# Loading the last expert's down-projection weights in four pieces and starting its down product as the pieces arrive

A Trainium2 kernel in raw Bass, reviewed for correctness before it was run.

## The reference

~~~python
import math
import jax, jax.numpy as jnp
from jax import lax
import numpy as np
D_MODEL = 1024
BATCH = 1
SEQ = 512
DEPTH = 1
DEC_BATCH = 8
DEC_SEQ = 1
PAST_LEN = 512
PAGE_SIZE = 128
H_DIFF = 4
DH_DIFF = 64
H_DSA = 8
DH_DSA = 64
H_IDX = 8
DH_IDX = 64
TOPK_MAX = 256
N_GROUPS = 4
EXPERTS_PER_GROUP = 8
N_EXPERTS = N_GROUPS * EXPERTS_PER_GROUP
D_EXPERT = 512
TOP_K_EXPERTS = 2
ROPE_THETA = 10000.0
EPS = 1e-6
Q_BLOCK = 128
DSA_Q_BLOCK = 64
W_DIFF = H_DIFF * 2 * DH_DIFF
W_DSA = H_DSA * DH_DSA
W_IDX_Q = H_IDX * DH_IDX
SPLIT_SIZES = (W_DIFF, W_DIFF, W_DIFF, W_DSA, W_DSA, W_DSA, W_IDX_Q, DH_IDX, H_IDX, D_MODEL, D_MODEL)
P_TOTAL = 3 * W_DIFF + 3 * W_DSA + W_IDX_Q + DH_IDX + H_IDX + 2 * D_MODEL
kernel_name = 'diffattn_dsa_hiermoe_step'
def rmsnorm(x, g):
    xf = x.astype(jnp.float32)
    y = xf * lax.rsqrt(jnp.mean(xf * xf, axis=-1, keepdims=True) + EPS)
    return (y * g.astype(jnp.float32)).astype(x.dtype)
def rope(x, pos):
    half = x.shape[-1] // 2
    inv_freq = jnp.power(ROPE_THETA, -jnp.arange(half, dtype=jnp.float32) / half)
    ang = pos.astype(jnp.float32)[:, None] * inv_freq[None, :]
    cos = jnp.cos(ang)[:, None, :]
    sin = jnp.sin(ang)[:, None, :]
    xf = x.astype(jnp.float32)
    x1, x2 = xf[..., :half], xf[..., half:]
    return jnp.concatenate([x1 * cos - x2 * sin, x2 * cos + x1 * sin], axis=-1).astype(x.dtype)
def to_blocks(a, block):
    b, t = a.shape[:2]
    return jnp.moveaxis(a.reshape((b, t // block, block) + a.shape[2:]), 1, 0)
def from_blocks(a):
    a = jnp.moveaxis(a, 0, 1)
    return a.reshape((a.shape[0], a.shape[1] * a.shape[2]) + a.shape[3:])
def gather_pages(cache, page_table):
    g = cache[page_table]
    return g.reshape((g.shape[0], g.shape[1] * g.shape[2]) + g.shape[3:])
def diff_attention(q, k, v, q_pos, lam):
    s = jnp.einsum('bqhcd,bkhcd->bhcqk', q, k).astype(jnp.float32) * (DH_DIFF ** -0.5)
    causal = jnp.arange(k.shape[1])[None, :] <= q_pos[:, None]
    p = jax.nn.softmax(jnp.where(causal, s, -jnp.inf), axis=-1)
    a = p[:, :, 0] - lam * p[:, :, 1]
    return jnp.einsum('bhqk,bkhe->bqhe', a.astype(v.dtype), v)
def dsa_attention(q, k, v, q_idx, k_idx, w_idx, q_pos, k_sel):
    causal = jnp.arange(k.shape[1])[None, :] <= q_pos[:, None]
    dots = jnp.einsum('bqhd,bkd->bqhk', q_idx, k_idx).astype(jnp.float32) * (DH_IDX ** -0.5)
    score = jnp.einsum('bqhk,bqh->bqk', jax.nn.relu(dots), w_idx.astype(jnp.float32))
    score = jnp.where(causal[None], score, -jnp.inf)
    _, idx = lax.top_k(score, k_sel)
    valid = idx <= q_pos[None, :, None]
    k_g = jax.vmap(lambda rows, ii: rows[ii])(k, idx)
    v_g = jax.vmap(lambda rows, ii: rows[ii])(v, idx)
    s = jnp.einsum('bqhd,bqkhd->bhqk', q, k_g).astype(jnp.float32) * (DH_DSA ** -0.5)
    p = jax.nn.softmax(jnp.where(valid[:, None], s, -jnp.inf), axis=-1)
    return jnp.einsum('bhqk,bqkhd->bqhd', p.astype(v.dtype), v_g)
def token_mixing(x, pos, past, lam_init, k_sel, q_block, dsa_block,
                 g_mix, w_in, g_q_diff, g_k_diff, lam_q1, lam_k1, lam_q2, lam_k2, g_subln,
                 g_q_dsa, g_k_dsa, w_o_diff, w_o_dsa, w_out):
    b, t, _ = x.shape
    h = rmsnorm(x, g_mix)
    proj = h @ w_in
    points = np.cumsum(SPLIT_SIZES)[:-1].tolist()
    (q_d, k_d, v_d, q_s, k_s, v_s, q_i, k_i, w_i, gt_d, gt_s) = jnp.split(proj, points, axis=-1)
    q_d = rope(rmsnorm(q_d.reshape(b, t, 2 * H_DIFF, DH_DIFF), g_q_diff), pos).reshape(b, t, H_DIFF, 2, DH_DIFF)
    k_d = rope(rmsnorm(k_d.reshape(b, t, 2 * H_DIFF, DH_DIFF), g_k_diff), pos).reshape(b, t, H_DIFF, 2, DH_DIFF)
    v_d = v_d.reshape(b, t, H_DIFF, 2 * DH_DIFF)
    q_s = rope(rmsnorm(q_s.reshape(b, t, H_DSA, DH_DSA), g_q_dsa), pos)
    k_s = rope(rmsnorm(k_s.reshape(b, t, H_DSA, DH_DSA), g_k_dsa), pos)
    v_s = v_s.reshape(b, t, H_DSA, DH_DSA)
    q_i = rope(q_i.reshape(b, t, H_IDX, DH_IDX), pos)
    k_i = rope(k_i[:, :, None, :], pos)[:, :, 0]
    w_i = w_i * (H_IDX ** -0.5)
    rows = (k_d, v_d, k_s, v_s, k_i)
    if past is None:
        kd_all, vd_all, ks_all, vs_all, ki_all = rows
    else:
        kd_all = jnp.concatenate([past[0], k_d.astype(past[0].dtype)], axis=1)
        vd_all = jnp.concatenate([past[1], v_d.astype(past[1].dtype)], axis=1)
        ks_all = jnp.concatenate([past[2], k_s.astype(past[2].dtype)], axis=1)
        vs_all = jnp.concatenate([past[3], v_s.astype(past[3].dtype)], axis=1)
        ki_all = jnp.concatenate([past[4], k_i.astype(past[4].dtype)], axis=1)
    f32 = jnp.float32
    lam = (jnp.exp(jnp.sum(lam_q1.astype(f32) * lam_k1.astype(f32)))
           - jnp.exp(jnp.sum(lam_q2.astype(f32) * lam_k2.astype(f32))) + lam_init)
    if q_block is None:
        o_d = diff_attention(q_d, kd_all, vd_all, pos, lam)
        o_s = dsa_attention(q_s, ks_all, vs_all, q_i, ki_all, w_i, pos, k_sel)
    else:
        o_d = from_blocks(lax.map(
            lambda a: diff_attention(a[0], kd_all, vd_all, a[1], lam),
            (to_blocks(q_d, q_block), pos.reshape(-1, q_block))))
        o_s = from_blocks(lax.map(
            lambda a: dsa_attention(a[0], ks_all, vs_all, a[1], ki_all, a[2], a[3], k_sel),
            (to_blocks(q_s, dsa_block), to_blocks(q_i, dsa_block), to_blocks(w_i, dsa_block),
             pos.reshape(-1, dsa_block))))
    o_d = rmsnorm(o_d, g_subln) * (1.0 - lam_init)
    y_d = o_d.reshape(b, t, W_DIFF) @ w_o_diff
    y_s = o_s.reshape(b, t, W_DSA) @ w_o_dsa
    merged = jax.nn.sigmoid(gt_d) * y_d + jax.nn.sigmoid(gt_s) * y_s
    return x + merged @ w_out, rows
def hier_moe(x, g_ffn, w_group, w_router, w_gate, w_up, w_down):
    b, t, d = x.shape
    h = rmsnorm(x, g_ffn).reshape(b * t, d)
    g_logits = jnp.dot(h, w_group).astype(jnp.float32)
    g_prob = jax.nn.softmax(g_logits, axis=-1)
    g_sel = jnp.argmax(g_logits, axis=-1)
    g_w = jnp.take_along_axis(g_prob, g_sel[:, None], axis=-1)
    e_logits = jnp.dot(h, w_router).astype(jnp.float32).reshape(-1, N_GROUPS, EXPERTS_PER_GROUP)
    e_in_group = jnp.take_along_axis(e_logits, g_sel[:, None, None], axis=1)[:, 0]
    top_val, top_idx = lax.top_k(e_in_group, TOP_K_EXPERTS)
    top_w = jax.nn.softmax(top_val, axis=-1) * g_w
    expert_id = g_sel[:, None] * EXPERTS_PER_GROUP + top_idx
    combine = jnp.einsum('nk,nke->en', top_w,
                         jax.nn.one_hot(expert_id, N_EXPERTS, dtype=jnp.float32)).astype(h.dtype)
    def add_expert(acc, params):
        wg, wu, wd, c = params
        act = jax.nn.silu(h @ wg) * (h @ wu)
        return acc + (act @ wd) * c[:, None], None
    out, _ = lax.scan(add_expert, jnp.zeros_like(h), (w_gate, w_up, w_down, combine))
    return out.reshape(b, t, d)
def setup_inputs(seed: int = 0) -> dict:
    key = jax.random.key(seed)
    ks = jax.random.split(key, 32)
    n_pages = PAST_LEN // PAGE_SIZE
    n_used = DEC_BATCH * n_pages
    n_pool = n_used + max(1, n_used // 4)
    page_table = jax.random.permutation(ks[0], n_pool)[:n_used].reshape(DEC_BATCH, n_pages).astype(jnp.int32)
    def normal(k, shape, scale=1.0):
        return scale * jax.random.normal(k, shape, jnp.float32)
    def gain(k, shape):
        return 1.0 + 0.02 * jax.random.normal(k, shape, jnp.float32)
    return {
        'x_prompt': normal(ks[1], (BATCH, SEQ, D_MODEL)),
        'x_sample': normal(ks[2], (DEC_BATCH, DEC_SEQ, D_MODEL)),
        'cache_diff_k': normal(ks[3], (DEPTH, n_pool, PAGE_SIZE, H_DIFF, 2, DH_DIFF)),
        'cache_diff_v': normal(ks[4], (DEPTH, n_pool, PAGE_SIZE, H_DIFF, 2 * DH_DIFF)),
        'cache_dsa_k': normal(ks[5], (DEPTH, n_pool, PAGE_SIZE, H_DSA, DH_DSA)),
        'cache_dsa_v': normal(ks[6], (DEPTH, n_pool, PAGE_SIZE, H_DSA, DH_DSA)),
        'cache_idx_k': normal(ks[7], (DEPTH, n_pool, PAGE_SIZE, DH_IDX)),
        'page_table': page_table,
        'g_mix': gain(ks[8], (DEPTH, D_MODEL)),
        'w_in': normal(ks[9], (DEPTH, D_MODEL, P_TOTAL), D_MODEL ** -0.5),
        'g_q_diff': gain(ks[10], (DEPTH, DH_DIFF)),
        'g_k_diff': gain(ks[11], (DEPTH, DH_DIFF)),
        'lam_q1': normal(ks[12], (DEPTH, DH_DIFF), 0.1),
        'lam_k1': normal(ks[13], (DEPTH, DH_DIFF), 0.1),
        'lam_q2': normal(ks[14], (DEPTH, DH_DIFF), 0.1),
        'lam_k2': normal(ks[15], (DEPTH, DH_DIFF), 0.1),
        'g_subln': gain(ks[16], (DEPTH, 2 * DH_DIFF)),
        'g_q_dsa': gain(ks[17], (DEPTH, DH_DSA)),
        'g_k_dsa': gain(ks[18], (DEPTH, DH_DSA)),
        'w_o_diff': normal(ks[19], (DEPTH, W_DIFF, D_MODEL), W_DIFF ** -0.5),
        'w_o_dsa': normal(ks[20], (DEPTH, W_DSA, D_MODEL), W_DSA ** -0.5),
        'w_out': normal(ks[21], (DEPTH, D_MODEL, D_MODEL), D_MODEL ** -0.5),
        'g_ffn': gain(ks[22], (DEPTH, D_MODEL)),
        'w_group': normal(ks[23], (DEPTH, D_MODEL, N_GROUPS), D_MODEL ** -0.5),
        'w_router': normal(ks[24], (DEPTH, D_MODEL, N_EXPERTS), D_MODEL ** -0.5),
        'w_gate': normal(ks[25], (DEPTH, N_EXPERTS, D_MODEL, D_EXPERT), D_MODEL ** -0.5),
        'w_up': normal(ks[26], (DEPTH, N_EXPERTS, D_MODEL, D_EXPERT), D_MODEL ** -0.5),
        'w_down': normal(ks[27], (DEPTH, N_EXPERTS, D_EXPERT, D_MODEL), D_EXPERT ** -0.5),
    }
def reference(x_prompt, x_sample, cache_diff_k, cache_diff_v, cache_dsa_k, cache_dsa_v, cache_idx_k,
              page_table, g_mix, w_in, g_q_diff, g_k_diff, lam_q1, lam_k1, lam_q2, lam_k2, g_subln,
              g_q_dsa, g_k_dsa, w_o_diff, w_o_dsa, w_out, g_ffn, w_group, w_router, w_gate, w_up, w_down):
    seq = x_prompt.shape[1]
    dec_seq = x_sample.shape[1]
    past_len = page_table.shape[1] * cache_diff_k.shape[2]
    pos_p = jnp.arange(seq, dtype=jnp.int32)
    pos_s = past_len + jnp.arange(dec_seq, dtype=jnp.int32)
    k_sel_p = min(TOPK_MAX, seq // 4)
    k_sel_s = min(TOPK_MAX, (past_len + dec_seq) // 4)
    y_p, y_s = x_prompt, x_sample
    rows_p, rows_s = [], []
    for l in range(DEPTH):
        lam_init = 0.8 - 0.6 * math.exp(-0.3 * l)
        mix_params = (g_mix[l], w_in[l], g_q_diff[l], g_k_diff[l], lam_q1[l], lam_k1[l], lam_q2[l], lam_k2[l],
                      g_subln[l], g_q_dsa[l], g_k_dsa[l], w_o_diff[l], w_o_dsa[l], w_out[l])
        moe_params = (g_ffn[l], w_group[l], w_router[l], w_gate[l], w_up[l], w_down[l])
        past = (gather_pages(cache_diff_k[l], page_table), gather_pages(cache_diff_v[l], page_table),
                gather_pages(cache_dsa_k[l], page_table), gather_pages(cache_dsa_v[l], page_table),
                gather_pages(cache_idx_k[l], page_table))
        y_p, r_p = token_mixing(y_p, pos_p, None, lam_init, k_sel_p, Q_BLOCK, DSA_Q_BLOCK, *mix_params)
        y_p = y_p + hier_moe(y_p, *moe_params)
        y_s, r_s = token_mixing(y_s, pos_s, past, lam_init, k_sel_s, None, None, *mix_params)
        y_s = y_s + hier_moe(y_s, *moe_params)
        rows_p.append(r_p)
        rows_s.append(r_s)
    new_diff_k_p = jnp.stack([r[0] for r in rows_p])
    new_diff_v_p = jnp.stack([r[1] for r in rows_p])
    new_dsa_k_p = jnp.stack([r[2] for r in rows_p])
    new_dsa_v_p = jnp.stack([r[3] for r in rows_p])
    new_idx_k_p = jnp.stack([r[4] for r in rows_p])
    new_diff_k_s = jnp.stack([r[0] for r in rows_s])
    new_diff_v_s = jnp.stack([r[1] for r in rows_s])
    new_dsa_k_s = jnp.stack([r[2] for r in rows_s])
    new_dsa_v_s = jnp.stack([r[3] for r in rows_s])
    new_idx_k_s = jnp.stack([r[4] for r in rows_s])
    return (y_p, y_s, new_diff_k_p, new_diff_v_p, new_dsa_k_p, new_dsa_v_p, new_idx_k_p,
            new_diff_k_s, new_diff_v_s, new_dsa_k_s, new_dsa_v_s, new_idx_k_s)
_drawn_inputs = setup_inputs
def setup_inputs(seed=0):
    import zlib
    import numpy as np
    out = dict(_drawn_inputs(seed))
    spreads = {}
    factors = {'g_k_diff': 2.704, 'lam_q2': 20.354, 'g_q_dsa': 8.0, 'g_k_dsa': 2.853, 'g_subln': 3.162}
    for name, (base, spread) in spreads.items():
        noise = np.random.default_rng([zlib.crc32(name.encode()), seed]).standard_normal(out[name].shape)
        drawn = base * np.exp(spread * noise) if base else spread * noise
        out[name] = __import__('jax').numpy.asarray(drawn.astype(out[name].dtype))
    for name, factor in factors.items():
        out[name] = (out[name] * factor).astype(out[name].dtype)
    return out
~~~

## The kernel before

This version passed the check below.

Parts that the change does not touch are left out, as marked.

~~~python
import concourse.bass as bass
from concourse import mybir
from contextlib import ExitStack
import numpy as np
F32, I32 = mybir.dt.float32, mybir.dt.int32
ALU = mybir.AluOpType
ACT = mybir.ActivationFunctionType
AX = mybir.AxisListType
D = 1024
KD = D // 128
SEQ, NS = 512, 8
NT = SEQ // 128
TILES = NT + 1
TOK = SEQ + NS
ROWS = [128] * NT + [NS]
H, DH = 8, 64
W = H * DH
NB = W // 128
PAGE, NPAGE = 128, 4
PAST = PAGE * NPAGE
TOPK = 128
P_TOTAL = 7 * W + DH + H + 2 * D
OFF = dict(qd=0, kd=W, vd=2 * W, qs=3 * W, ks=4 * W, vs=5 * W, qi=6 * W, kw=7 * W,
           gd=7 * W + DH + H, gs=7 * W + DH + H + D)
NG, EG = 4, 8
NE = NG * EG
DE = 512
CAP = 64
NX = 2 * TOK // CAP
NBLK = NE + NX
NO_ROW = 65536.0
DEPTH = (4, 4, 3)
FIRST = 3
EPS = 1e-6
LAM_INIT = 0.2
MASKED, TAKEN = -2.0e38, -3.0e38
C_ID, C_LT, C_ONE, C_CM = 0, 128, 256, 384
C_E, C_ET, C_HM, C_IOTA, C_TOK, C_THR, C_MH, C_PAR = 896, 960, 968, 976, 1040, 1045, 1061, 1069
C_DH, C_DB, C_SB, C_END = 1070, 1074, 1082, 1086
# ... lines 40 to 76 left out
ORDER = ["qi", "kw", "ks", "qs", "vs", "kd", "qd", "vd"]
UNITS = [(k, i) for k in ORDER for i in range(TILES)]
NORMED = ("ks", "qs", "kd", "qd")
TURNED = ("qi", "kw") + NORMED
STORED = ("kw", "ks", "kd", "vs", "vd")
WIDTH = {k: W for k in ORDER} | {"kw": DH + H}
NEXT_COLUMNS = [(OFF[k], WIDTH[k]) for k in ORDER] + [(OFF["gd"], W), (OFF["gd"] + W, W)]
# ... lines 84 to 103 left out
def normalise_inputs(nc, io, s):
    with ExitStack() as ctx:
        sq = ctx.enter_context(nc.sbuf_tensor("n_sq", [128, D], F32))
        ms = ctx.enter_context(nc.sbuf_tensor("n_ms", [128, TILES], F32))
        rs = ctx.enter_context(nc.sbuf_tensor("n_rs", [128, TILES], F32))
        xn = ctx.enter_context(nc.sbuf_tensor("n_xn", [128, 2, D], F32))
        tp = ctx.enter_context(nc.psum_tensor("n_tp", [128, 2, 4, 128], F32))
        sem = lambda n: s.first_sems.append(nc.alloc_semaphore("n_" + n)) or s.first_sems[-1]
# ... lines 112 to 172 left out
IDX_FROM = 12
IDX_STEPS = [(t, h) for t in range(1, NT) for h in range(H)]
TK_ROUNDS = TOPK // 8
KEPT_PAGES = 3
PAIRS = NS // 2
def project(nc, io, s):
    U = len(UNITS)
    with ExitStack() as ctx:
        sb = lambda n, sh, dt=F32: ctx.enter_context(nc.sbuf_tensor("p_" + n, sh, dt))
        ps = lambda n, sh: ctx.enter_context(nc.psum_tensor("p_" + n, sh, F32))
        sem = lambda n: s.next_sems.append(nc.alloc_semaphore("p_" + n)) or s.next_sems[-1]
# ... lines 184 to 197 left out
        relu_s = sb("relu_s", [64, PAST + 1])
        wcol, wtmp, ew = sb("wcol", [64, 1]), sb("wtmp", [64, H]), sb("ew", [64, NS])
        z = [ps(f"z{n}", [128, W]) for n in range(3)]
        tp = [ps(f"tp{n}", [128, W]) for n in range(2)]
# ... lines 202 to 214 left out
        SAMPLE_AT = IDX_FROM
        X_SAMPLE = PAIRS + 3
# ... lines 217 to 271 left out
        def _(pe):
            nt = ne = 0
            def turn(u):
                nonlocal nt
                if u < 0 or not is_turned(UNITS[u]):
                    return
                k, i = UNITS[u]
# ... lines 279 to 299 left out
            for u in range(U + 2):
# ... lines 301 to 343 left out
                if u == SAMPLE_AT + 1:
                    pe.wait_ge(samp, 3)
                    bank = take_bank()
                    nc.tensor.matmul(bank[0:NS, :], ew[:], relu_s[:, 0:PAST], start=True, stop=True).then_inc(x_ready, 1)
                    bank = take_bank()
                    nc.tensor.matmul(bank[0:NS, 0:1], ew[:], relu_s[:, PAST:PAST + 1], start=True, stop=True).then_inc(x_ready, 1)
        @block.scalar
        def _(act):
            ns = nt = nx = nz = 0
            for u in range(U + 2):
# ... lines 354 to 372 left out
                if v >= 0 and is_turned(UNITS[v]):
# ... lines 374 to 384 left out
                    else:
                        dst = (qiT if k == "qi" else s.T[k])[:, :, 128 * i:128 * i + p]
                        ins = nc.scalar.copy(dst, bank[:, 0:NB * p].rearrange("f (j t) -> f j t", j=NB))
                    if not (k == "qi" and i == NT):
                        ins.then_inc(turn_out, 1)
                    else:
# ... lines 391 to 429 left out
        def _(dve):
# ... lines 431 to 509 left out
            for u in range(U):
# ... lines 511 to 538 left out
                if u == SAMPLE_AT:
# ... lines 540 to 542 left out
                    link(nc.vector.tensor_reduce(wcol[:], wtmp[:], AX.X, ALU.add))
                    link(nc.vector.tensor_scalar(ew[:], s.c[0:64, C_ET:C_HM], wcol[:], None, ALU.mult))
                    dve.sem_inc(samp, 1)
                    dve.sem_inc(x_free, 1)
# ... lines 547 to 558 left out
KQV = dict(d=("qd", "kd", "vd"), s=("qs", "ks", "vs"))
A_UNITS = [(t, kind, h) for t in range(NT) for kind in "ds" for h in range(H)]
JOBS = [(t, kind, h if kind == "s" else h // 2, n) for n, (t, kind, h) in enumerate(A_UNITS) if kind == "s" or h % 2]
JOB_OF = {n: next(q for q, j in enumerate(JOBS) if j[3] >= n) for n in range(len(A_UNITS))}
LAG = 3
STEPS = len(A_UNITS) + LAG + 1
PASSES = [(k, c) for k in range(2) for c in range(2)]
GATES = [(q, i) for q in range(len(PASSES)) for i in range(TILES)]
GATE_PARTS = [(u, j) for u, (q, i) in enumerate(GATES) for j in range(KD if i < NT else 1)]
GATE_FROM, GATE_RATE = 1, 2
# ... lines 569 to 571 left out
GATE_DONE = [next(n for n in range(STEPS + 1) if (u, KD - 1 if i < NT else 0) in gate_parts(n)) for u, (q, i) in enumerate(GATES)]
SQUARES_OF_TILE = [max(n for n, (t, kind, h) in enumerate(A_UNITS) if (t, kind) == (tile, "d")) for tile in range(NT)]
KEYS = [(k, b, n) for k in "ds" for b in range(NS) for n in range(NPAGE)]
KEY_FROM, KEY_PLACES = 3, 4
CACHE = dict(kd="cache_diff_k", ks="cache_dsa_k", vd="cache_diff_v", vs="cache_dsa_v")
def attend_prompt(nc, io, s):
    UN, JN = len(A_UNITS), len(JOBS)
    with ExitStack() as ctx:
        sb = lambda n, sh, dt=F32: ctx.enter_context(nc.sbuf_tensor("a_" + n, sh, dt))
        ps = lambda n, sh: ctx.enter_context(nc.psum_tensor("a_" + n, sh, F32))
        sem = lambda n: ctx.enter_context(nc.semaphore("a_" + n))
# ... lines 583 to 588 left out
        S = [ps(f"S{n}", [128, W]) for n in range(2)]
        T = [ps(f"T{n}", [128, W]) for n in range(2)]
        O = [ps(f"O{n}", [128, W]) for n in range(2)]
        G = [ps(f"G{n}", [128, W]) for n in range(2)]
# ... lines 593 to 862 left out
SLOTS_A = len(PASSES) * NT
RING = 3
PRODUCTS = [(q, i) for q in range(2) for i in range(NT)] + [(q, i) for i in range(NT) for q in range(2, 4)]
PRODUCTS += [(q, NT) for q in range(4)]
PLACES = 8
VALUES_AT = {}
# ... lines 869 to 871 left out
SOFTMAX_AT = {1: "d", 6: "s"}
OD_AT = 7
PAGES = [(c, b, n) for _sl in range(SLOTS_A) for c, bs in (VALUES_AT.get(_sl, ("", [])),) for b in bs for n in range(NPAGE)]
OUT_TILES = [0, 1, NT, 2, 3]
HW = DE // 2
EXTRA_AT = NE - 3
EXPERT_WEIGHTS = ("w_gate", "w_up", "w_down")
LATER = [(FIRST, 1)]
for _e in range(FIRST + 1, NE):
    LATER += [(_e, 0), (_e, 1), (_e - 1, 2)] if _e < NE - 1 else [(_e - 1, 2), (_e, 0), (_e, 1), (_e, 2)]
def load_expert(eng, io, s, e, n):
    r = e % DEPTH[n]
    for b, part in s.ew[n][r]:
        eng.dma_start(part, s.expert(io[EXPERT_WEIGHTS[n]], e, n)[:, b:b + part.shape[1], :]).then_inc(s.ew_in[n][r], 16)
def weights_in(s, e, n):
    return s.ew_in[n][e % DEPTH[n]], 16 * len(s.ew[n][e % DEPTH[n]]) * (e // DEPTH[n] + 1)
def weight_row(s, n, r, b):
    return next(part[:, b - first] for first, part in s.ew[n][r] if first <= b < first + part.shape[1])
def merge(nc, io, s):
    R = NS * H
    with ExitStack() as ctx:
        sb = lambda n, sh, dt=F32: ctx.enter_context(nc.sbuf_tensor("g_" + n, sh, dt))
        ps = lambda n, sh: ctx.enter_context(nc.psum_tensor("g_" + n, sh, F32))
        sem = lambda n: ctx.enter_context(nc.semaphore("g_" + n))
# ... lines 896 to 900 left out
        B = [ps(f"B{n}", [128, W]) for n in range(2)]
# ... lines 902 to 912 left out
        S = [S0, P]
# ... lines 914 to 946 left out
        def _(sp):
# ... lines 948 to 959 left out
            for e in range(2):
                for n in range(3):
                    load_expert(sp, io, s, e, n)
            sp.wait_ge(turned, 2 * TILES)
            load_expert(sp, io, s, 2, 0)
            sp.wait_ge(summed, 2 * TILES - 1)
            load_expert(sp, io, s, 2, 1)
            sp.wait_ge(summed, 2 * TILES)
            load_expert(sp, io, s, 2, 2)
            sp.wait_ge(s.x_stored, 16 * TILES)
            sp.wait_ge(s.h_stored, 16 * TILES)
            load_expert(sp, io, s, FIRST, 0)
        @block.gpsimd
        def _(pool):
# ... lines 974 to 1283 left out
        def _(dve):
# ... lines 1285 to 1378 left out
            def decide(i):
# ... lines 1380 to 1382 left out
                LG = ring[2][0:p, 64 * (a % 2):64 * (a % 2) + NG]
                LE = ring[2][0:p, 64 * (a % 2) + NG:64 * (a % 2) + NG + NE]
# ... lines 1385 to 1402 left out
            def place(i):
# ... lines 1404 to 1408 left out
                RK = ring[2][0:p, 128 + 32 * (a % 2):160 + 32 * (a % 2)]
# ... lines 1410 to 1412 left out
                v.tensor_scalar(Wk[0:p, 0], oh, s.c[0:p, C_TOK + i:C_TOK + i + 1], None, ALU.mult).then_inc(tab_in, 1)
            def share(i):
                a, p = order(i), ROWS[i]
                oh, rank, wt = s.oh[0:p, i], s.rank[0:p, i], s.wt[0:p, i]
                v.tensor_tensor(Rk[0:p, :, 1, :], bcast(iota(CAP)[0:p], 2, 1), bcast(rank, CAP, 2), ALU.is_equal)
                dve.wait_ge(weighed, 2 * a + 2)
                link(v.tensor_scalar(gden[0:p], dl[0:p], 1.0, gs[0:p], ALU.add, ALU.mult))
                link(v.reciprocal(wt[:, 0:1], gden[0:p]))
                link(v.tensor_tensor(wt[:, 1:2], wt[:, 0:1], dl[0:p], ALU.mult))
                for k in range(2):
                    last = v.tensor_scalar(Wk[0:p, 1, k], oh[:, k, :], wt[:, k:k + 1], None, ALU.mult)
                last.then_inc(shares_in, 1)
                link(v.tensor_tensor(s.Cpre[0:p], s.Cpre[0:p], C[0:p], ALU.add))
            dve.wait_ge(sel_up, 1)
            link(v.tensor_copy(selb[:, 0:PAST], P[0:R, :]))
            link(v.tensor_copy(selb[:, PAST:PAST + 1], O[0:R, 0:1]))
            dve.sem_inc(sel_read, 1)
            for i, k in enumerate("ds"):
                link(v.tensor_tensor(prod[0:NS, :], s.row["q" + k], s.row["k" + k], ALU.mult))
                link(v.tensor_reduce(nk[:, i, :], prod[0:NS, :].rearrange("p (h d) -> p h d", h=H), AX.X, ALU.add))
            dve.sem_inc(nk_ready, 1)
            link(v.memset(s.oh[:], 0.0))
            link(v.memset(s.rank[:], 0.0))
            link(v.memset(s.wt[:], 0.0))
            link(v.memset(s.Cpre[:], 0.0))
            jb = lambda ap: ap.rearrange("p (j b) -> p j b", j=NB)
            for sl in range(SLOTS_A):
                if sl - 1 in SOFTMAX_AT:
                    largest(SOFTMAX_AT[sl - 1])
                if sl == OD_AT:
                    own_heads(0)
                if sl == OD_AT + 1:
                    dve.wait_ge(ext_ready, 1)
                    link(v.tensor_copy(od[:], S0[:, 0:NB * NS]))
                    v.tensor_tensor(oq[:], od[:], od[:], ALU.mult).then_inc(oq_ready, 1)
                if sl == OD_AT + 3:
                    dve.wait_ge(o_sum, 1)
                    v.tensor_scalar(orr[:], S0[:, 64:64 + NB * NS], 1.0 / (2 * DH), EPS, ALU.mult, ALU.add).then_inc(orr_ready, 1)
                    own_heads(1)
                if sl == OD_AT + 4:
                    dve.wait_ge(o_rs, 1)
                    link(v.tensor_scalar(orr[:], orx[:], s.gsub[:], None, ALU.mult))
                    v.tensor_tensor(s.oT["d"][:, :, SEQ:TOK], jb(od[:]), jb(orr[:]), ALU.mult).then_inc(oT_ready, 1)
                    samples_out(0, S0[:, 128:144])
                if sl == SLOTS_A - 3:
                    own_heads(2)
                if sl == SLOTS_A - 1:
                    samples_out(1, O[:, 0:16])
                if sl - 1 in SOFTMAX_AT:
                    weigh(SOFTMAX_AT[sl - 1])
                merge_tile(sl)
                if sl == 1:
                    dve.wait_ge(nk_up, 1)
                    link(v.tensor_tensor(nkh[:], O[0:R, 16:32].rearrange("r (c h) -> r c h", c=2), bcast(s.c[0:R, C_HM:C_IOTA], 2, 1), ALU.mult))
                    link(v.tensor_reduce(snew[:], nkh[:], AX.X, ALU.add))
                    dve.sem_inc(nk_read, 1)
                if sl - 1 in SOFTMAX_AT:
                    weights_turned(SOFTMAX_AT[sl - 1])
            branches()
            add_x(0, 0)
            fold_gain()
            add_x(0, 1)
            add_x(1, 0)
            decide(0)
            add_x(1, 1)
            place(0)
            share(0)
            add_x(NT, 0)
            add_x(NT, 1)
            decide(1)
            add_x(2, 0)
            place(1)
            share(1)
            decide(NT)
            add_x(2, 1)
            place(NT)
            share(NT)
            decide(2)
            add_x(3, 0)
            place(2)
            share(2)
            add_x(3, 1)
            decide(3)
            place(3)
            dve.wait_ge(tabled, TILES)
            link(v.tensor_scalar(unfilled, TBt[0:CAP, :], 0.0, NO_ROW, ALU.is_equal, ALU.mult))
            v.scalar_tensor_tensor(s.table[:, 0:NE], TBt[0:CAP, :], -1.0, unfilled, ALU.add, ALU.add).then_inc(table_ready, 1)
            link(v.tensor_scalar(early, TBt[0:CAP, :], 1.0 + SEQ, NO_ROW, ALU.is_lt, ALU.mult))
            link(v.scalar_tensor_tensor(s.to_s[:, 0:NE], TBt[0:CAP, :], -1.0 - SEQ, early, ALU.add, ALU.add))
            share(3)
            dve.wait_ge(tabled, TILES + 1)
            v.tensor_copy(s.share[:, 0:NE], TBw)
def experts(nc, io, s):
    with ExitStack() as ctx:
        sb = lambda n, sh, dt=F32: ctx.enter_context(nc.sbuf_tensor("e_" + n, sh, dt))
        ps = lambda n, sh: ctx.enter_context(nc.psum_tensor("e_" + n, sh, F32))
        sem = lambda n: ctx.enter_context(nc.semaphore("e_" + n))
        idx = sb("idx", [CAP, 2], I32)
        xg = s.xg
        xT = sb("xT", [128, 2, KD, CAP])
        hid = sb("hid", [128, HW])
        sig = den = a = hid
        s.ew[1][FIRST].append((4, sb("up", [128, 4 * DE]).rearrange("p (j c) -> p j c", c=DE)))
        aT = sb("aT", [128, 2, 128])
        y = [sb(f"y{n}", [CAP, D]) for n in range(2)]
        TX, AT = ps("TX", [128, KD, CAP]), s.bankO[:, 0:256].rearrange("p (f t) -> p f t", f=2)
        CT, TB = s.bankO[:, 320:320 + NE], s.bankO[:, 352:352 + 2 * NX]
        spare = s.w[:, 0].rearrange("p j c -> p (j c)")
        M = 2 * TILES
        cnt, xe, Xi, Xex = (spare[:, NE * n:NE * n + NE] for n in range(4))
        X, slot, few, blk, rl = (spare[:, 128 + 10 * n:138 + 10 * n] for n in range(5))
        eid = spare[:, 180:180 + NX + 1]
        unfilled, early = spare[0:CAP, 200:200 + NX], spare[0:CAP, 216:216 + NX]
        cmp = spare[:, 256:256 + NE * NX].rearrange("p (a b) -> p a b", a=NE)
        cmpe = spare[:, 768:768 + NE * NX].rearrange("p (b e) -> p b e", b=NX)
        big = spare[:, 1280:1280 + M * NE].rearrange("p (m e) -> p m e", m=M)
        cmpb = spare[:, 1600:1600 + M * NX].rearrange("p (m b) -> p m b", m=M)
        Bk = spare[:, 1760:1760 + M * NX].rearrange("p (m b) -> p m b", m=M)
        Wk = spare[:, 1920:1920 + 2 * M * NX].rearrange("p (m x b) -> p m x b", m=M, x=2)
        Rk = spare[:, 2240:2240 + M * 2 * CAP].rearrange("p (m c) -> p m c", m=M)
        G, U, Y = ([ps(f"{k}{n}", [128, w]) for n in range(2)] for k, w in (("G", W), ("U", W), ("Y", W)))
        (x_turned, xT_out, g_done, u_done, gated, chain, a_ready, a_turned, aT_out, d_done, y_out, idx_ready, x_started, y_added, y_passed, counted, extra_chain, extra_in,
         extra_tabled, extra_ready, extra_counted) = map(sem, (
            "x_turned xT_out g_done u_done gated chain a_ready a_turned aT_out d_done y_out idx_ready x_started y_added y_passed counted extra_chain extra_in "
            "extra_tabled extra_ready extra_counted").split())
        xg_in = s.xg_in
        block = ctx.enter_context(nc.Block())
        own = lambda ap, h: ap.rearrange("p (q f) -> p q f", f=4)[:, :, 2 * h:2 * h + 2]
        pair = lambda ap: ap.rearrange("p (q f) -> p q f", f=2)
        every = lambda ap, f: ap.rearrange("p (q f) -> p f q", f=2)[:, f, :]
        uses = lambda n: len(range(0, NE, DEPTH[n]))
        def turn_rows(j):
            for b in range(KD):
                last = nc.tensor.transpose(TX[:, b, :], xg[j][:, 128 * b:128 * b + 128], s.ident[0:CAP, 0:CAP])
            return last
        def up_product(bank, j, n, r):
            for b in range(KD):
                for h in range(2):
                    last = nc.tensor.matmul(pair(bank[CAP * h:CAP * h + CAP, 0:HW]), xT[:, j, b, :], own(weight_row(s, n, r, b), h),
                                            start=b == 0, stop=b == KD - 1)
            return last
        def turn_hidden():
            for f in range(2):
                last = nc.tensor.transpose(AT[:, f, :], every(a[:], f), s.ident[:])
            return last
        def down_product(bank, r):
            for b in range(4):
                for h in range(2):
                    last = nc.tensor.matmul(bank[CAP * h:CAP * h + CAP, :], aT[:, b % 2, CAP * (b // 2):CAP * (b // 2) + CAP],
                                            weight_row(s, 2, r, b)[:, W * h:W * h + W], start=b == 0, stop=b == 3)
            return last
        def extra_blocks(eng):
            eng.wait_ge(extra_counted, 1)
            return eng.value_load(s.ctl[0:1, NX:NX + 1], min_val=0, max_val=NX)
        def extra(eng, step, n=None):
            n = extra_blocks(eng) if n is None else n
            with eng.If(n > 0):
                eng.wait_ge(extra_ready, 1)
                with eng.Fori(0, n) as b:
                    step(eng, b)
                eng.nop()
            eng.nop()
        @block.sync
        def _(sp):
            for e, n in LATER:
                if e >= DEPTH[n]:
                    sp.wait_ge((g_done, u_done, d_done)[n], e - DEPTH[n] + 1)
                load_expert(sp, io, s, e, n)
            def step(sp, b):
                e = sp.value_load(s.ctl[0:1, bass.ds(b, 1)], min_val=0, max_val=NE - 1)
                sp.wait_ge(y_out, b + NE)
                for n, wt in enumerate(EXPERT_WEIGHTS):
                    sp.dma_start(s.ew[n][0][0][1], s.expert(io[wt], e, n)).then_inc(s.ew_in[n][0], 16)
                sp.nop()
            extra(sp, step)
            sp.wait_ge(y_added, 32 * NE)
        @block.tensor
        def _(pe):
            def rows(e):
                pe.wait_ge(xg_in[e % 2], 16 * (e // 2 + 1))
                if e:
                    pe.wait_ge(xT_out, e)
                turn_rows(e % 2).then_inc(x_turned, 1)
            nc.tensor.matmul(CT, s.c[:, C_ONE:C_CM], s.Cpre[:], start=True, stop=True, skip_group_check=True).then_inc(counted, 1)
            rows(0)
            for e in range(NE):
                j = e % 2
                pe.wait_ge(xT_out, e + 1)
                if e >= 2:
                    pe.wait_ge(a_ready, e - 1)
                pe.wait_ge(*weights_in(s, e, 0))
                up_product(G[j], j, 0, e % DEPTH[0]).then_inc(g_done, 1)
                pe.wait_ge(*weights_in(s, e, 1))
                up_product(U[j], j, 1, e % DEPTH[1]).then_inc(u_done, 1)
                if e + 1 < NE:
                    rows(e + 1)
                pe.wait_ge(a_ready, e + 1)
                if e:
                    pe.wait_ge(aT_out, e)
                turn_hidden().then_inc(a_turned, 1)
                pe.wait_ge(aT_out, e + 1)
                pe.wait_ge(*weights_in(s, e, 2))
                if e >= 2:
                    pe.wait_ge(y_out, e - 1)
                down_product(Y[j], e % DEPTH[2]).then_inc(d_done, 1)
            pe.wait_ge(extra_in, 1)
            for m in range(M):
                p = ROWS[m // 2]
                last = nc.tensor.matmul(TB, Rk[0:p, m, :], Wk[0:p, m].rearrange("p x b -> p (x b)"), start=m == 0, stop=m == M - 1,
                                        skip_group_check=True)
            last.then_inc(extra_tabled, 1)
            def step(pe, b):
                pe.wait_ge(xg_in[0], b * 16 + NE * 8 + 16)
                pe.wait_ge(y_out, b + NE)
                pe.sem_inc(x_started, 1)
                turn_rows(0).then_inc(x_turned, 1)
                pe.wait_ge(xT_out, b + NE + 1)
                pe.wait_ge(s.ew_in[0][0], b * 16 + uses(0) * 16 + 16)
                up_product(G[0], 0, 0, 0).then_inc(g_done, 1)
                pe.wait_ge(s.ew_in[1][0], b * 16 + uses(1) * 16 + 16)
                up_product(U[0], 0, 1, 0).then_inc(u_done, 1)
                pe.wait_ge(a_ready, b + NE + 1)
                turn_hidden().then_inc(a_turned, 1)
                pe.wait_ge(aT_out, b + NE + 1)
                pe.wait_ge(s.ew_in[2][0], b * 16 + uses(2) * 16 + 16)
                down_product(Y[0], 0).then_inc(d_done, 1)
                pe.nop()
            extra(pe, step)
        @block.scalar
        def _(act):
            for e in range(NE):
                j = e % 2
                act.wait_ge(g_done, e + 1)
                if e:
                    act.wait_ge(a_ready, e)
                nc.scalar.activation(sig[:], G[j][:, 0:HW], ACT.Sigmoid).then_inc(gated, 1)
                act.wait_ge(d_done, e + 1)
                if e >= 2:
                    act.wait_ge(y_added, 32 * (e - 1))
                for h in range(2):
                    last = nc.scalar.activation(y[j][:, W * h:W * h + W], Y[j][CAP * h:CAP * h + CAP, :], ACT.Copy,
                                                scale=s.share[CAP * h:CAP * h + CAP, e:e + 1])
                last.then_inc(y_out, 1)
            def step(act, b):
                act.wait_ge(g_done, b + NE + 1)
                nc.scalar.activation(sig[:], G[0][:, 0:HW], ACT.Sigmoid).then_inc(gated, 1)
                act.wait_ge(d_done, b + NE + 1)
                act.wait_ge(y_added, b * 32 + NE * 32)
                for h in range(2):
                    last = nc.scalar.activation(y[0][:, W * h:W * h + W], Y[0][CAP * h:CAP * h + CAP, :], ACT.Copy,
                                                scale=s.share[CAP * h:CAP * h + CAP, bass.ds(b + NE, 1)])
                last.then_inc(y_out, 1)
                act.nop()
            extra(act, step)
        @block.vector
        def _(dve):
            v = nc.vector
            def spread(e):
                dve.wait_ge(x_turned, e + 1)
                if e >= 2:
                    dve.wait_ge(u_done, e - 1)
                v.tensor_tensor(xT[:, e % 2], TX[:], bcast(s.gffn[:], CAP, 2), ALU.mult).then_inc(xT_out, 1)
            link = Chain(dve, extra_chain)
            iota = lambda n: s.c[:, C_IOTA:C_IOTA + n]
            oh, rank = s.oh[:].rearrange("p t k e -> p (t k) e"), s.rank[:].rearrange("p t k -> p (t k)")
            wt = s.wt[:].rearrange("p t k -> p (t k)")
            def blocks_of_experts():
                dve.wait_ge(g_done, NE - DEPTH[0] + 1)
                dve.wait_ge(counted, 1)
                link(v.tensor_copy(cnt, CT))
                link(v.tensor_tensor(cmp, bcast(cnt, NX, 2), bcast(s.c[:, C_THR:C_MH], NE, 1), ALU.is_gt))
                link(v.tensor_reduce(xe, cmp, AX.X, ALU.add))
                link(v.tensor_tensor_scan(Xi, s.c[:, C_ONE:C_ONE + NE], xe, 0.0, ALU.mult, ALU.add))
                link(v.tensor_tensor(Xex, Xi, xe, ALU.subtract))
                link(v.tensor_tensor(cmpe, bcast(Xi, NX, 1), bcast(iota(NX), NE, 2), ALU.is_le))
                link(v.tensor_reduce(eid[:, 0:NX], cmpe, AX.X, ALU.add))
                link(v.tensor_scalar(eid[:, 0:NX], eid[:, 0:NX], float(NE - 1), None, ALU.min))
                link(v.tensor_copy(eid[:, NX:NX + 1], Xi[:, NE - 1:NE]))
                v.tensor_copy(s.ctl[:], eid[0:1, :]).then_inc(extra_counted, 1)
            def slots_of_blocks():
                link(v.tensor_tensor(big, oh, bcast(Xex, M, 1), ALU.mult))
                link(v.tensor_reduce(X, big, AX.X, ALU.add))
                link(v.tensor_scalar(X, X, -1.0, float(CAP), ALU.add, ALU.mult))
                link(v.tensor_tensor(slot, X, rank, ALU.add))
                link(v.tensor_scalar(few, rank, float(CAP), -1.0e6, ALU.is_lt, ALU.mult))
                link(v.tensor_tensor(slot, slot, few, ALU.add))
                link(v.tensor_tensor(cmpb, bcast(slot, NX, 2), bcast(s.c[:, C_THR:C_MH], M, 1), ALU.is_ge))
                link(v.tensor_reduce(blk, cmpb, AX.X, ALU.add))
                link(v.tensor_scalar(rl, blk, -float(CAP), None, ALU.mult))
                link(v.tensor_tensor(rl, rl, slot, ALU.add))
            def tables_of_blocks():
                for h in range(2):
                    v.tensor_tensor(Rk[:, :, CAP * h:CAP * h + CAP], bcast(iota(CAP), M, 1), bcast(rl, CAP, 2), ALU.is_equal)
                link(v.tensor_tensor(Bk, bcast(iota(NX), M, 1), bcast(blk, NX, 2), ALU.is_equal))
                for k in range(2):
                    own = lambda ap: ap.rearrange("p (t k) b -> p t k b", k=2)[:, :, k]
                    v.tensor_tensor(own(Wk[:, :, 0, :]), own(Bk), bcast(s.c[:, C_TOK:C_THR], NX, 2), ALU.mult)
                v.tensor_tensor(Wk[:, :, 1, :], Bk, bcast(wt, NX, 2), ALU.mult).then_inc(extra_in, 1)
            def tables_out():
                dve.wait_ge(extra_tabled, 1)
                link(v.tensor_scalar(unfilled, TB[0:CAP, 0:NX], 0.0, NO_ROW, ALU.is_equal, ALU.mult))
                link(v.scalar_tensor_tensor(s.table[:, NE:NBLK], TB[0:CAP, 0:NX], -1.0, unfilled, ALU.add, ALU.add))
                link(v.tensor_scalar(early, TB[0:CAP, 0:NX], 1.0 + SEQ, NO_ROW, ALU.is_lt, ALU.mult))
                link(v.scalar_tensor_tensor(s.to_s[:, NE:NBLK], TB[0:CAP, 0:NX], -1.0 - SEQ, early, ALU.add, ALU.add))
                v.tensor_copy(s.share[:, NE:NBLK], TB[:, NX:2 * NX]).then_inc(extra_ready, 1)
            spread(0)
            for e in range(NE):
                j = e % 2
                dve.wait_ge(gated, e + 1)
                v.tensor_tensor(den[:], sig[:], G[j][:, 0:HW], ALU.mult).then_inc(chain, 1)
                dve.wait_ge(chain, e + 1)
                dve.wait_ge(u_done, e + 1)
                if e:
                    dve.wait_ge(a_turned, e)
                v.tensor_tensor(a[:], den[:], U[j][:, 0:HW], ALU.mult).then_inc(a_ready, 1)
                dve.wait_ge(a_turned, e + 1)
                if e:
                    dve.wait_ge(d_done, e)
                v.tensor_copy(aT[:], AT[:]).then_inc(aT_out, 1)
                if e + 1 < NE:
                    spread(e + 1)
                if e == EXTRA_AT:
                    blocks_of_experts()
                if e == EXTRA_AT + 1:
                    slots_of_blocks()
                    tables_of_blocks()
            tables_out()
            def step(dve, b):
                dve.wait_ge(x_turned, b + NE + 1)
                v.tensor_tensor(xT[:, 0], TX[:], bcast(s.gffn[:], CAP, 2), ALU.mult).then_inc(xT_out, 1)
                dve.wait_ge(gated, b + NE + 1)
                v.tensor_tensor(den[:], sig[:], G[0][:, 0:HW], ALU.mult).then_inc(chain, 1)
                dve.wait_ge(chain, b + NE + 1)
                dve.wait_ge(u_done, b + NE + 1)
                v.tensor_tensor(a[:], den[:], U[0][:, 0:HW], ALU.mult).then_inc(a_ready, 1)
                dve.wait_ge(a_turned, b + NE + 1)
                v.tensor_copy(aT[:], AT[:]).then_inc(aT_out, 1)
                dve.nop()
            extra(dve, step)
        @block.gpsimd
        def _(pool):
            pool.wait_ge(s.h_stored, 16 * TILES)
            for n in range(2):
                gather_rows(nc, s, n, s.table[:, n:n + 1])
            pool.wait_ge(s.x_stored, 16 * TILES)
            def add_rows(n, rows, to_s):
                nc.gpsimd.indirect_dma_start(out=io["y_p"], out_offset=bass.IndirectOffsetOnAxis(ap=rows, axis=0),
                                             in_=y[n][:], in_offset=None, bounds_check=SEQ - 1, oob_is_err=False,
                                             compute_op=ALU.add).then_inc(y_added, 16)
                nc.gpsimd.indirect_dma_start(out=io["y_s"], out_offset=bass.IndirectOffsetOnAxis(ap=to_s, axis=0),
# ... lines 1763 to 1792 left out
def step_kernel(nc, io):
# ... lines 1794 to 1796 left out
    s.rows = nc.dram_tensor("token_rows", (TOK, D), F32, kind="Internal").ap()
    s.gate_rows = nc.dram_tensor("gate_rows", (4 * NT, 128, W), F32, kind="Internal").ap()
    s.queries = {k: nc.dram_tensor("queries_" + k, (NS, W), F32, kind="Internal").ap() for k in "ds"}
    s.expert = lambda ap, e, n: ap[0, e].rearrange("(p j) c -> p j c", j=KD if n < 2 else 4)
    def tensors(stack, prefix):
        return lambda n, sh, dt=F32: stack.enter_context(nc.sbuf_tensor(prefix + n, sh, dt))
    with ExitStack() as top:
        sb = tensors(top, "k_")
        sem = lambda n: top.enter_context(nc.semaphore(n))
# ... lines 1806 to 1825 left out
        with ExitStack() as att:
# ... lines 1827 to 1839 left out
            s.side = top.enter_context(nc.sbuf_tensor("k_side", [128, 8 * W], F32, side="right"))
# ... lines 1841 to 1856 left out
        s.bankO = top.enter_context(nc.psum_tensor("x_O", [128, W], F32))
# ... lines 1858 to 1862 left out
        x, spare_rows = s.x[:].rearrange("p t d -> p (t d)"), s.rowbuf[:, 0:2].rearrange("p n w -> p (n w)")
        s.ew = [whole(s.w[:, 0], up(s.oTs[:].rearrange("p k j t -> p (k j t)")[:, 0:KD * DE]), up(flat(s.merged[:])), up(x[:, 0:KD * DE])),
                whole(s.w[:, 1], up(s.side[:]), s.w_out[:, 0]) + [[(0, up(spare_rows)), (2, up(x[:, KD * DE:]))]],
                whole(down(flat(s.xT[:])[:, 0:4 * D]), down(flat(s.page[:])), down(flat(s.w_out[:, 1])))]
        s.ew_in = [[sem(f"ew_in{n}{j}") for j in range(DEPTH[n])] for n in range(3)]
        s.xg_in = [sem(f"xg_in{n}") for n in range(2)]
        s.x_stored, s.h_stored = sem("x_stored"), sem("h_stored")
        merge(nc, io, s)
        experts(nc, io, s)
INPUTS = ["x_prompt", "x_sample", "cache_diff_k", "cache_diff_v", "cache_dsa_k", "cache_dsa_v", "cache_idx_k", "page_table", "g_mix",
          "w_in", "g_q_diff", "g_k_diff", "lam_q1", "lam_k1", "lam_q2", "lam_k2", "g_subln", "g_q_dsa", "g_k_dsa", "w_o_diff",
          "w_o_dsa", "w_out", "g_ffn", "w_group", "w_router", "w_gate", "w_up", "w_down"]
KEPT = [("kd", W, (4, 2, DH)), ("vd", W, (4, 2 * DH)), ("ks", W, (H, DH)), ("vs", W, (H, DH)), ("ki", DH, (DH,))]
OUTPUTS = ([("y_p", (SEQ, D), (1, SEQ, D)), ("y_s", (NS, D), (NS, 1, D))]
           + [(f"new_{n}_p", (SEQ, w), (1, 1, SEQ, *sh)) for n, w, sh in KEPT]
           + [(f"new_{n}_s", (NS, w), (1, NS, 1, *sh)) for n, w, sh in KEPT])
def kernel(**inputs):
# ... lines 1880 to 1885 left out
    io = {n[3:]: nc.dram_tensor(n, a.shape, mybir.dt.from_np(a.dtype), kind="ExternalInput").ap() for n, a in arrays.items()}
    for name, shape, _ in OUTPUTS:
        io[name] = nc.dram_tensor("out_" + name, shape, F32, kind="ExternalOutput").ap()
# ... lines 1889 to 1892 left out
~~~

## The change

The down product of the last expert sits at the tail of the kernel and had to wait for the whole `w_down` block to land. The change splits that one load into four DMAs, one per contraction row block, each adding 16 to the slot's existing semaphore. The tensor engine then waits before each row block for that block's share of the count, so the matmuls of early blocks overlap the arrival of later ones. All other experts and the extra blocks keep the single load and single wait.

~~~diff
--- before.py
+++ after.py
@@ -1554,14 +1554,21 @@
         def turn_hidden():
             for f in range(2):
                 last = nc.tensor.transpose(AT[:, f, :], every(a[:], f), s.ident[:])
             return last
-        def down_product(bank, r):
+        def down_product(bank, r, arrivals=()):
             for b in range(4):
+                if arrivals:
+                    nc.tensor.wait_ge(*arrivals[b])
                 for h in range(2):
                     last = nc.tensor.matmul(bank[CAP * h:CAP * h + CAP, :], aT[:, b % 2, CAP * (b // 2):CAP * (b // 2) + CAP],
                                             weight_row(s, 2, r, b)[:, W * h:W * h + W], start=b == 0, stop=b == 3)
             return last
+        LAST_IN = s.ew_in[2][(NE - 1) % DEPTH[2]]
+        LAST_ARRIVALS = [(LAST_IN, 16 * ((NE - 1) // DEPTH[2] + b + 1)) for b in range(4)]
+        def last_in_pieces(sp):
+            for b in range(4):
+                sp.dma_start(s.ew[2][(NE - 1) % DEPTH[2]][0][1][:, b:b + 1, :], s.expert(io["w_down"], NE - 1, 2)[:, b:b + 1, :]).then_inc(LAST_IN, 16)
         def extra_blocks(eng):
             eng.wait_ge(extra_counted, 1)
             return eng.value_load(s.ctl[0:1, NX:NX + 1], min_val=0, max_val=NX)
         def extra(eng, step, n=None):
@@ -1576,9 +1583,12 @@
         def _(sp):
             for e, n in LATER:
                 if e >= DEPTH[n]:
                     sp.wait_ge((g_done, u_done, d_done)[n], e - DEPTH[n] + 1)
-                load_expert(sp, io, s, e, n)
+                if (e, n) == (NE - 1, 2):
+                    last_in_pieces(sp)
+                else:
+                    load_expert(sp, io, s, e, n)
             def step(sp, b):
                 e = sp.value_load(s.ctl[0:1, bass.ds(b, 1)], min_val=0, max_val=NE - 1)
                 sp.wait_ge(y_out, b + NE)
                 for n, wt in enumerate(EXPERT_WEIGHTS):
@@ -1610,12 +1620,14 @@
                 if e:
                     pe.wait_ge(aT_out, e)
                 turn_hidden().then_inc(a_turned, 1)
                 pe.wait_ge(aT_out, e + 1)
-                pe.wait_ge(*weights_in(s, e, 2))
+                arrivals = LAST_ARRIVALS if e == NE - 1 else ()
+                if not arrivals:
+                    pe.wait_ge(*weights_in(s, e, 2))
                 if e >= 2:
                     pe.wait_ge(y_out, e - 1)
-                down_product(Y[j], e % DEPTH[2]).then_inc(d_done, 1)
+                down_product(Y[j], e % DEPTH[2], arrivals).then_inc(d_done, 1)
             pe.wait_ge(extra_in, 1)
             for m in range(M):
                 p = ROWS[m // 2]
                 last = nc.tensor.matmul(TB, Rk[0:p, m, :], Wk[0:p, m].rearrange("p x b -> p (x b)"), start=m == 0, stop=m == M - 1,
~~~

## The check

The check is the build for the chip, then a run in the instruction-level simulator with its race detector on. The run must end, and the outputs must be finite and agree with the reference within bounds. The ways it can end:

A. it passes
B. a data race: two accesses to the same memory (SBUF, PSUM or DRAM) that nothing orders, a PSUM bank conflict among them
C. a semaphore race: a wait that different increments can meet, or an increment or clear that is not ordered with a wait and can change what the wait sees
D. deadlock or hang: instructions wait on each other for ever, whether the build finds the cycle, the simulator stops, or the run times out
E. NaN or inf turns up in an output or on the way
F. wrong values: finite, but they differ from the reference by more than the check allows
G. a read of memory that was never written or still holds another tile's data, or an access out of bounds
H. the build refuses the kernel: no space, an operand or instruction that the hardware rules do not allow, or a check of the builder such as low-precision accumulation
I. the chip stops the program with an error

## The review, before the run

**Counts.** `DEPTH[2]` is 3, so expert 31 uses slot 31 % 3 = 1. That slot served experts 1, 4, ..., 28 before, which is ten loads. `whole(down(...), down(...), down(...))` appears to give one part per slot, so the semaphore stands at 160. `LAST_ARRIVALS` is 16·(10 + b + 1), that is 176, 192, 208, 224. Four pieces of 16 end exactly at 224. The totals agree, so no wait is starved.

**Start of the loads.** SP first passes `sp.wait_ge((g_done, u_done, d_done)[n], e - DEPTH[n] + 1)`, which is `d_done >= 29`. Expert 28, the last reader of slot 1, is then finished. PE had waited for 160 before that product, so earlier loads are settled. Write after read on the slot is safe.

**Order among the four pieces.** This place deserves the least trust. `last_in_pieces` issues four `sp.dma_start(...).then_inc(LAST_IN, 16)` back to back, with no wait between them. All four are in flight on one semaphore.

PE then waits at intermediate values, `nc.tensor.wait_ge(*arrivals[b])`. The wait for 176 is meant to say that piece 0 has landed. It only says that sixteen increments have arrived since 160.

The Trainium skill (DMA: Bandwidth & Descriptors) says a DMA's 16 counts come from up to 16 independently finishing engines. It also says that two DMAs in flight on one semaphore can fill each other's count. Each piece spans 128 partitions, so it spreads over 16 engines.

A concrete case: engines 0 to 7 finish their shares of pieces 0 and 1 while engines 8 to 15 have finished nothing. The count is 160 + 8 + 8 = 176. PE starts block 0 while half the partitions of that block still hold expert 28's weights. Issuing all four from SP does not repair this, because the same page says completion is not FIFO per issuing engine. Only the last wait, 224, is unambiguous, since it needs every increment.

The wait for 176 can therefore be met by different increments, and so can 192 and 208. A detector that does not assume completion order within a queue should reject these waits as a semaphore race. If increments land whole and in issue order, the values come out right. A pass is possible only if the checker also grants that order.

The surrounding code avoids relying on it. `s.ew_in` holds one semaphore per weight slot and `s.xg_in` one per gather slot. Where a slot has three parts, `weights_in` waits for their sum. The same care here would mean one semaphore per piece.

**Other users of the semaphore.** The extra loop loads and waits only on `s.ew_in[n][0]`, with `uses(2)` = 11 loads there. Slot 1 is not touched again, so no later threshold shifts.

**Shapes.** Source and destination are both `[:, b:b + 1, :]`, that is [128, 1, 1024] in F32. `weight_row` reads `part[:, b - first]` from the same rows. Dtype and bounds agree, and the four pieces tile the block without overlap.

**PSUM.** The waits fall between matmuls of an open group. `start=b == 0, stop=b == 3` and the two 64-partition halves are unchanged. `pe.wait_ge(y_out, e - 1)` still guards bank `Y[1]`. No other engine reads it before `d_done`.

**Other operands.** `aT` is guarded by `aT_out`, e + 1, before the product, as before.

**Deadlock.** The loads depend on `d_done` 29 only, and PE reaches it without needing the pieces. There is no cycle.

**Scope.** The extra step calls `down_product(Y[0], 0)` with the empty default, so no wait enters its loop. `LAST_IN` and its list are defined before the engine bodies.

**Numerics.** The same products are accumulated in the same order.

Chances: A 24%, B 6%, C 65%, D 1%, E 0.5%, F 1.5%, G 1%, H 0.5%, I 0.5%.

Forecast: C.

## The result

The version failed with a semaphore race.

~~~text
SemaphoreRace: PE (I-9601) waits for semaphore $129 ew_in21 >= 176, which can be met by SP (I-7607) (incremented it to 176) and also by SP (I-7610) (incremented it to 224): on hardware the wait may pass after either.
~~~

## The repair

A later version passed the same check. Against the failing version:

~~~diff
--- before.py
+++ after.py
@@ -1557,23 +1557,23 @@
             return last
         def down_product(bank, r, arrivals=()):
             for b in range(4):
                 if arrivals:
                     nc.tensor.wait_ge(*arrivals[b])
                 for h in range(2):
                     last = nc.tensor.matmul(bank[CAP * h:CAP * h + CAP, :], aT[:, b % 2, CAP * (b // 2):CAP * (b // 2) + CAP],
                                             weight_row(s, 2, r, b)[:, W * h:W * h + W], start=b == 0, stop=b == 3)
             return last
-        LAST_IN = s.ew_in[2][(NE - 1) % DEPTH[2]]
-        LAST_ARRIVALS = [(LAST_IN, 16 * ((NE - 1) // DEPTH[2] + b + 1)) for b in range(4)]
+        last_in = [sem(f"last_in{b}") for b in range(4)]
+        LAST_ARRIVALS = [(last_in[b], 16) for b in range(4)]
         def last_in_pieces(sp):
             for b in range(4):
-                sp.dma_start(s.ew[2][(NE - 1) % DEPTH[2]][0][1][:, b:b + 1, :], s.expert(io["w_down"], NE - 1, 2)[:, b:b + 1, :]).then_inc(LAST_IN, 16)
+                sp.dma_start(s.ew[2][(NE - 1) % DEPTH[2]][0][1][:, b:b + 1, :], s.expert(io["w_down"], NE - 1, 2)[:, b:b + 1, :]).then_inc(last_in[b], 16)
         def extra_blocks(eng):
             eng.wait_ge(extra_counted, 1)
             return eng.value_load(s.ctl[0:1, NX:NX + 1], min_val=0, max_val=NX)
         def extra(eng, step, n=None):
             n = extra_blocks(eng) if n is None else n
             with eng.If(n > 0):
                 eng.wait_ge(extra_ready, 1)
                 with eng.Fori(0, n) as b:
                     step(eng, b)
~~~

## Why

The fault lies in two lines. `LAST_ARRIVALS = [(LAST_IN, 16 * ((NE - 1) // DEPTH[2] + b + 1)) for b in range(4)]` sets the thresholds. `last_in_pieces` issues four `sp.dma_start(...)` calls, each ending in `.then_inc(LAST_IN, 16)`, with nothing between them.

`DEPTH[2]` is 3, so expert 31 uses slot 31 % 3 = 1. `LAST_IN` is therefore `s.ew_in[2][1]`, which `sem(f"ew_in{n}{j}")` names `ew_in21`, the semaphore in the message. Ten earlier experts (1, 4, ..., 28) used the slot. At 16 per load they leave the count at 160.

In issue order the four pieces bring it to 176, 192, 208 and 224. The message's figures agree: SP I-7607 is credited with 176 and SP I-7610 with 224. They are the first and the fourth piece, since 160 + 16 = 176 and 160 + 64 = 224.

Before block 0 the tensor engine waits for 176. That value only says that sixteen increments have arrived since 160. All four pieces can be in flight when the wait is meant to tell them apart.

No wait in the kernel orders their completion, and the detector grants no order: by its message the fourth piece's increment may meet the wait for 176 in place of the first's. This is what the tool means by a wait that can be met by I-7607 and also by I-7610. Partial counts of several pieces can also add up to 176, as in the review's example. With such partial counts the wait can pass before all of block 0 has landed.

The sum was right. The total of 224 is reached, and a wait for that last value needs every increment. What fails is reading an intermediate count as proof that one particular DMA is done.

The earlier loads of the slot do not have this trouble. SP waits for `d_done` of the slot's previous user before it loads again, and the tensor engine waited for that user's weights before its product. Only one load is then in flight on the semaphore.

In the repair, `last_in = [sem(f"last_in{b}") for b in range(4)]` makes one semaphore per piece. `.then_inc(last_in[b], 16)` and `(last_in[b], 16)` tie each wait to the one DMA that feeds it. Sixteen on `last_in[b]` can come only from piece b, so completion order no longer matters.

This cures the fault and does not just silence the check. `ew_in21` now stays at 160, which disturbs no later wait, because the extra loop uses only slot 0 of each weight.

The rest of the change stayed as it was and passed: the split into four pieces, the `wait_ge` inside `down_product`, the branch in the SP loop and the `arrivals` choice in the PE loop. The waits inside an open accumulation group were thus not at fault.

A single wait for 224 before the product should also be free of the race, at the cost of the overlap (not run).

The message names one wait and two of the four increments. It does not show whether the waits for 192 and 208 would be reported too, nor whether the simulator's values would have been right.

## On a chip

It could do harm on a chip: block 0 could be multiplied while some partitions still hold expert 28's weights, giving wrong values with no error. This rests on the Trainium skill's page "DMA: Bandwidth & Descriptors", which says a DMA's engines finish independently and reports stale partitions on trn2 when two DMAs in flight shared a semaphore. This kernel was not run on a chip.

## The review in hindsight

The review forecast C and named the cause. The deciding step was to ask what the wait for 176 proves after finding that the totals agreed: "It only says that sixteen increments have arrived since 160." It then built a concrete count, 160 + 8 + 8 = 176, in which no piece is complete.

It also saw that issuing all four from SP gives no completion order, and it proposed "one semaphore per piece", which is what the repair does. The part count per slot was hedged with "appears"; the message's 176 and 224 confirm it.

Its example mixes partial increments of pieces 0 and 1, while the tool's message sets the first piece against the fourth. Both come from the same missing order, so this is no flaw.

## What to carry to other kernels

When one DMA is split into pieces and a consumer waits for each piece, check that no two of the pieces in flight share a semaphore. While the pieces are in flight together, a cumulative threshold below the total does not say which DMA has landed, even when one engine issues them all in order. Use one semaphore per piece in flight, as the passing version does. Correct totals do not close this question: for each wait, ask which increments could bring the count to its value.
